# A change to a kernel

A Trainium2 kernel in raw Bass. Each change is traced through the code before it is run; then its result is given, and at the end why.

## The inputs

From the reference program:

~~~python
D_MODEL = 1024
BATCH = 1
SEQ = 512
DEPTH = 1
DEC_BATCH = 8
DEC_SEQ = 4
PAST_LEN = 1024
PAGE_SIZE = 128
HEAD_DIM = 64
N_HEADS = (D_MODEL // 2) // HEAD_DIM
H_KV = 2
GROUP = N_HEADS // H_KV
CMP_BLOCK = 32
CMP_STRIDE = 16
CMP_HIDDEN = 2 * HEAD_DIM
SEL_BLOCK = 64
TOP_N = 16
WINDOW = 512
D_CONV = D_MODEL // 2
CONV_WIDTH = 3
D_FF = 128 * ((8 * D_MODEL // 3 + 127) // 128)
N_BUCKETS = 32
MAX_DISTANCE = 128
Q_BLOCK = 64
N_SUB = 3
EPS = 1e-6
NEG_INF = -1e9
FORCE_BONUS = 1e3
IN_SIZES = (N_HEADS * HEAD_DIM, 2 * H_KV * HEAD_DIM, 2 * H_KV * HEAD_DIM, 2 * H_KV * HEAD_DIM,
            3 * N_HEADS, D_CONV, D_CONV, D_CONV, 2 * D_MODEL)
IN_WIDTH = sum(IN_SIZES)
kernel_name = "nsa_shortconv_macaron_adaln_step"
_drawn_inputs = setup_inputs
def setup_inputs(seed: int = 0) -> dict:
    key = jax.random.key(seed)
    ks = iter(jax.random.split(key, 32))
    nrm = lambda shape, scale: jax.random.normal(next(ks), shape, jnp.float32) * scale
    n_pages = PAST_LEN // PAGE_SIZE
    n_used = DEC_BATCH * n_pages
    n_phys = n_used + max(1, n_used // 4)
    win_buf = min(WINDOW, PAST_LEN)
    kv_row = (2, H_KV, HEAD_DIM)
    inputs = {
        "x_prompt": nrm((BATCH, SEQ, D_MODEL), 1.0),
        "x_sample": nrm((DEC_BATCH, DEC_SEQ, D_MODEL), 1.0),
        "cache_kv_cmp": nrm((DEPTH, n_phys, PAGE_SIZE) + kv_row, 1.0),
        "cache_kv_sel": nrm((DEPTH, n_phys, PAGE_SIZE) + kv_row, 1.0),
        "state_kv_win": nrm((DEPTH, DEC_BATCH, win_buf) + kv_row, 1.0),
        "state_conv": nrm((DEPTH, DEC_BATCH, CONV_WIDTH - 1, D_CONV), 1.0),
        "page_table": jax.random.permutation(next(ks), n_phys)[:n_used].reshape(DEC_BATCH, n_pages).astype(jnp.int32),
        "c_prompt": nrm((BATCH, D_MODEL), 1.0),
        "c_sample": nrm((DEC_BATCH, D_MODEL), 1.0),
        "w_ada": nrm((DEPTH, D_MODEL, N_SUB * 3 * D_MODEL), 0.5 * D_MODEL ** -0.5),
        "b_ada": nrm((DEPTH, N_SUB * 3 * D_MODEL), 0.02),
        "g_norm": 1.0 + nrm((DEPTH, N_SUB, D_MODEL), 0.05),
        "w_ffn1_gu": nrm((DEPTH, D_MODEL, 2 * D_FF), D_MODEL ** -0.5),
        "w_ffn1_down": nrm((DEPTH, D_FF, D_MODEL), D_FF ** -0.5),
        "w_ffn2_gu": nrm((DEPTH, D_MODEL, 2 * D_FF), D_MODEL ** -0.5),
        "w_ffn2_down": nrm((DEPTH, D_FF, D_MODEL), D_FF ** -0.5),
        "w_in": nrm((DEPTH, D_MODEL, IN_WIDTH), D_MODEL ** -0.5),
        "w_cmp1": nrm((DEPTH, 2, CMP_BLOCK, HEAD_DIM, CMP_HIDDEN), (CMP_BLOCK * HEAD_DIM) ** -0.5),
        "w_cmp2": nrm((DEPTH, 2, CMP_HIDDEN, HEAD_DIM), CMP_HIDDEN ** -0.5),
        "pe_cmp": nrm((DEPTH, 2, CMP_BLOCK, HEAD_DIM), 0.1),
        "w_conv": nrm((DEPTH, CONV_WIDTH, D_CONV), CONV_WIDTH ** -0.5),
        "w_nsa_out": nrm((DEPTH, N_HEADS * HEAD_DIM, D_MODEL), (N_HEADS * HEAD_DIM) ** -0.5),
        "w_conv_out": nrm((DEPTH, D_CONV, D_MODEL), D_CONV ** -0.5),
        "w_out": nrm((DEPTH, D_MODEL, D_MODEL), D_MODEL ** -0.5),
        "rel_bias": nrm((N_BUCKETS, N_HEADS), 0.5),
        "g_final": 1.0 + nrm((D_MODEL,), 0.05),
    }
    return inputs
def setup_inputs(seed=0):
    import zlib
    import numpy as np
    out = dict(_drawn_inputs(seed))
    spreads = {}
    factors = {'cache_kv_cmp': 7.028, 'cache_kv_sel': 8.0, 'pe_cmp': 8.0, 'rel_bias': 5.191}
    for name, (base, spread) in spreads.items():
        noise = np.random.default_rng([zlib.crc32(name.encode()), seed]).standard_normal(out[name].shape)
        drawn = base * np.exp(spread * noise) if base else spread * noise
        out[name] = __import__('jax').numpy.asarray(drawn.astype(out[name].dtype))
    for name, factor in factors.items():
        out[name] = (out[name] * factor).astype(out[name].dtype)
    return out
~~~

## The kernel

This version passes the check below. Parts that the changes do not touch are left out, as marked.

~~~python
from contextlib import ExitStack
import numpy as np
import concourse.bass as bass
from concourse import mybir
F32 = mybir.dt.float32
F32R = mybir.dt.float32r
I32 = mybir.dt.int32
ALU = mybir.AluOpType
ACT = mybir.ActivationFunctionType
AX = mybir.AxisListType
P = 128
D = 1024
KD = D // P
TP, NB, SQ = 512, 8, 4
TS = NB * SQ
T = TP + TS
HT = T // 2
PA = TP - HT
DFF = 2816
KF = DFF // P
HD, NH, GQ = 64, 8, 4
PAST, PAGE = 1024, 128
NPG = PAST // PAGE
NPHYS = 80
WIN = 512
NC = 63
NCP = 31
NSEL = 14
DC = 512
KC = DC // P
NMOD = 9
EPS = 1e-6
NEG = -1e9
LA = 1155
LW = WIN + SQ - 1
SEL_W = PAST + TS
WIN_W = WIN + TS
RAWS, SPLITS = 4, 2
DOWN_K = [(0, 6), (6, 6), (12, 5), (17, 5)]
OFF_Q, OFF_KV, OFF_GN, OFF_H, OFF_B, OFF_C, OFF_MG = 0, 512, 1280, 1304, 1816, 2328, 2840
U_GU1 = 0
U_DN1 = U_GU1 + 2 * KF
U_WIN = U_DN1 + 4 * KD
U_MGB = U_WIN + 23
U_MGA = U_MGB + 2 * KD
U_NSA = U_MGA + KD
U_OUT = U_NSA + KD
U_GU2 = U_OUT + KD
U_DN2 = U_GU2 + 2 * KF
U_END = U_DN2 + 4 * KD
O_GU1 = 3
O_DN1 = O_GU1 + 2 * KF
O_WIN = O_DN1 + KD
O_MGB = O_WIN + 23
O_NSA = O_MGB + 2 * KD
O_OUT = O_NSA + KD
O_GU2 = O_OUT + KD
O_DN2 = O_GU2 + 2 * KF
def unit_k(u):
    for base in (U_DN1, U_DN2):
        if base <= u < base + 4 * KD:
            return DOWN_K[(u - base) % 4][1]
    if U_MGB <= u < U_MGA:
        return 8 if (u - U_MGB) % 2 == 0 else 4
    return 4 if U_NSA <= u < U_OUT else 8
C_ID, C_J, C_M, C_X, C_JI, C_VAL, C_END = 0, 128, 256, 384, 448, 462, 463
V_BADA, V_G, V_GF, V_WC, V_PE, V_END = 0, 72, 96, 104, 116, 148
S_SEL, S_WIN, S_CMP, S_END = 0, SEL_W, SEL_W + WIN_W, SEL_W + WIN_W + NC
S_PARTS = [(S_CMP, S_END), (S_WIN, S_CMP), (S_SEL, S_WIN)]
def build(nc, d):
    with ExitStack() as ctx:
        def sb(stack, name, shape, dt=F32):
            return stack.enter_context(nc.sbuf_tensor(name, shape, dt))
        def sem(name):
            return ctx.enter_context(nc.semaphore(name))
        h = sb(ctx, "h", [P, KD, T])
        mods = sb(ctx, "mods", [P, 72, NMOD])
# ... lines 78 to 83 left out
        cst = sb(ctx, "cst", [P, C_END])
        ones = sb(ctx, "ones", [P, P])
        vec = sb(ctx, "vec", [P, V_END])
        kcT = sb(ctx, "kcT", [P, NB, NC])
        vc = sb(ctx, "vc", [NC, NB, P])
        peb = sb(ctx, "peb", [P, 2])
        sres = sb(ctx, "sres", [P, TS])
        ident = cst[:, C_ID:C_ID + P]
        s0 = ExitStack()
        w1 = sb(s0, "w1", [P, 2, 16, P])
        w2 = sb(s0, "w2", [P, 2, HD])
        ch = sb(s0, "ch", [P, 2, 2 * NPG, 8, 2, 2, 8])
# ... lines 96 to 98 left out
        Fsb = sb(s0, "Fsb", [NH, LA + LW])
        hank = sb(s0, "hank", [P, NH, 512])
        toep = sb(s0, "toep", [P, NH, 512])
        ada = sb(s0, "ada", [P, 2, KD, 512])
        cs = sb(s0, "cs", [P, KD, NMOD])
        csil = sb(s0, "csil", [P, KD, NMOD])
        ptab = sb(s0, "ptab", [1, NB * NPG], I32)
        s0.close()
        sr = ExitStack()
        raw = sb(sr, "raw", [P, RAWS, 8, P])
        wh = sb(sr, "wh", [P, SPLITS, 8, P], F32R)
        wl = sb(sr, "wl", [P, SPLITS, 8, P], F32R)
        uh = sb(sr, "uh", [P, KD, T], F32R)
        ul = sb(sr, "ul", [P, KD, T], F32R)
        hh = sb(sr, "hh", [P, KF, T], F32R)
        hl = sb(sr, "hl", [P, KF, T], F32R)
        sr.close()
        sa = ExitStack()
        toepg = sb(sa, "toepg", [P, GQ, 512])
        bsel = sb(sa, "bsel", [P, PAST])
        bwin = sb(sa, "bwin", [P, WIN])
# ... lines 120 to 170 left out
        PS = ctx.enter_context(nc.psum_tensor("PS", [P, 8, 512], F32))
        def out2(s):
            return PS[:, 2 * s:2 * s + 2, 0:HT]
        def halves(ap):
            return ap.rearrange("p (a t) -> p a t", a=2)
        def f(ap):
            return ap.bitcast(F32)
# ... lines 178 to 180 left out
        ch_in = [sem(f"ch_in{i}") for i in range(2)]
# ... lines 182 to 184 left out
        toep_out = sem("toep_out")
        x_in = sem("x_in")
        cond_in = sem("cond_in")
        ada_in = [sem(f"ada_in{i}") for i in range(2)]
        ada_used = sem("ada_used")
        ones_set = sem("ones_set")
        f_ready = sem("f_ready")
        f_copied = sem("f_copied")
        flip_ready = sem("flip_ready")
        flip_copied = sem("flip_copied")
        csil_ready = sem("csil_ready")
        ada_ready = sem("ada_ready")
        ada_copied = sem("ada_copied")
        mods_ready = sem("mods_ready")
        pe_ready = sem("pe_ready")
        pe_copied = sem("pe_copied")
        pre_ready = sem("pre_ready")
        hid_ready = sem("hid_ready")
        cmp_ready = sem("cmp_ready")
        cmp_copied = sem("cmp_copied")
        raw_in = [sem(f"raw_in{i}") for i in range(RAWS)]
# ... lines 206 to 283 left out
            def __init__(self, eng, s):
                self.eng, self.s, self.n = eng, s, 0
            def __call__(self, ins):
                self.n += 1
                ins.then_inc(self.s, 1)
                self.eng.wait_ge(self.s, self.n)
        block = ctx.enter_context(nc.Block())
        def sample_o(o, g, hb, q):
            t0 = TP + 16 * hb
            return o[64 * g:64 * g + 64, :, t0:t0 + 16].rearrange("p r (b q) -> p q r b", q=SQ)[:, q]
        def sample_psum(g, hb, q):
            src = PS[64 * g:64 * g + 64, 6 + hb, 0:P].rearrange("p (b h q) -> p q h b", b=4, h=NH)
            return src[:, SQ - 1 - q, 4 * g:4 * g + 4]
        def prompt_psum(g, u):
            return PS[64 * g:64 * g + 64, 6 + u % 2, :].rearrange("p (r q) -> p r q", r=GQ)
        JOBS = [(g, i, br) for g in range(2) for i in range(4) for br in range(3)]
# ... lines 300 to 302 left out
        def nkeys(i, br):
            return 8 * i + 7 if br == 0 else P * (i + 1)
        def toep_cols(i, br):
            c = 384 - P * i
            return slice(c + 31, c + 32 + 16 * (8 * i + 6), 16) if br == 0 else slice(c, 512)
        @block.sync
        def _(sp_):
            e = sp_
            e.dma_start(ptab[:, :], d["ptab"]).then_inc(ptab_in, 16)
            e.dma_start(w1[:, :, :, :], d["w1"]).then_inc(comp_in, 16)
            e.dma_start(w2[:, :, :], d["w2"]).then_inc(comp_in, 16)
            e.dma_start(vec[:, :], d["vec"]).then_inc(consts_in, 16)
            e.wait_ge(ptab_in, 16)
            def pages(t):
                for j in range(2 * NPG):
                    r = e.value_load(ptab[0:1, 16 * t + j:16 * t + j + 1], min_val=0, max_val=NPHYS - 1)
                    e.dma_start(ch[:, t % 2, j].rearrange("p a b c n -> p (a b c n)"),
                                d["cmp_pages"][bass.ds(r, 1)].rearrange("o p n -> (o p) n")
                                ).then_inc(ch_in[t % 2], 16)
            pages(0)
            e.dma_start(cst[:, :], d["cst"]).then_inc(consts_in, 16)
            e.dma_start(oneh[:, :], d["oneh"]).then_inc(bias_in, 16)
            e.dma_start(relx[:, :], d["relx"]).then_inc(bias_in, 16)
            e.dma_start(cs[:, :, :], d["cT"]).then_inc(cond_in, 16)
            pages(1)
            for j in range(2):
                e.dma_start(ada[:, j], d["w_ada"][j]).then_inc(ada_in[j], 16)
            e.dma_start(h[:, :, :], d["xT"]).then_inc(x_in, 16)
            e.wait_ge(f_copied, 4)
            e.dma_start(d["F"], Fsb[:, :]).then_inc(bias_out, 16)
            e.wait_ge(bias_out, 16)
            for hd in range(NH):
                e.dma_start(hank[:, hd, :], bass.AP(tensor=d["F"].tensor, offset=hd * (LA + LW) + 516,
                                                    ap=[[1, P], [1, 512]])).then_inc(hank_in, 16)
            for t in range(2, 4):
                e.wait_ge(pre_ready, 2 * (t - 1))
                pages(t)
            e.wait_ge(flip_copied, NH)
            e.dma_start(d["toep"], toep[:, :, :]).then_inc(toep_out, 16)
            with e.Fori(1, 9) as i:
                for j in range(2):
                    e.wait_ge(ada_used, 2 * i + j - 1)
                    e.dma_start(ada[:, j], d["w_ada"][bass.ds(2 * i + j, 1)].rearrange("o p k n -> (o p) k n")
                                ).then_inc(ada_in[j], 16)
            e.dma_start(d["win_old"], d["win_src"]).then_inc(win_sent, 16)
            e.wait_ge(ada_used, 18)
            e.wait_ge(cmp_ready, 1)
            e.wait_ge(toep_out, 16)
            def load(u, src, more=0):
                s = u % RAWS
                n = src.shape[-1] // P
                if u >= RAWS:
                    e.wait_ge(lo_ready, u - RAWS + 1 + more)
                e.dma_start(raw[:, s, 0:n, :].rearrange("p k m -> p (k m)"), src).then_inc(raw_in[s], 16)
            def row(ap, i):
                return ap[bass.ds(i, 1)].rearrange("o p n -> (o p) n")
            def ffn_loads(w_gu, w_dn, ug, ud):
                for u in range(4):
                    load(ug + u, w_gu[u])
                with e.Fori(0, KF // 2 - 1) as i:
                    for j in range(4):
                        load(ug + 4 + j, row(w_gu, 4 * i + 4 + j), 4 * i)
                with e.Fori(0, KD) as m:
                    for j, (k0, n) in enumerate(DOWN_K):
                        load(ud + j, row(w_dn, m)[:, k0 * P:(k0 + n) * P], 4 * m)
# ... lines 368 to 399 left out
            for b in range(4):
                r0 = 32 * b
                fd = d["F"].tensor
                L = LA + LW
# ... lines 404 to 411 left out
            for hb in range(2):
                for v in range(2):
                    for b in range(4):
# ... lines 415 to 417 left out
                        for j in range(NPG):
                            bj = (4 * hb + b) * NPG + j
                            r = e.value_load(d["ptab"][0:1, bj:bj + 1], min_val=0, max_val=NPHYS - 1)
                            e.dma_start(kv[:, b, j, :], d["sel_pages"][v][bass.ds(r, 1)].rearrange("o p n -> (o p) n")
                                        ).then_inc(kv_in[b], 16)
                        e.dma_start(kv[:, b, NPG:NPG + 4, :], d["win_tiles"][v, 4 * hb + b]).then_inc(kv_in[b], 16)
            e.wait_ge(p_evac, GQ * len(JOBS) // 2)
            e.dma_start(toepg[:, :, :], d["toep"][:, GQ:NH, :]).then_inc(toepg_in, 16)
            e.wait_ge(p_evac, GQ * len(JOBS))
            e.wait_ge(so_hi, 2)
# ... lines 428 to 438 left out
            e.wait_ge(gate_in, 24 * 16)
            e.wait_ge(toep_out, 16)
        @block.gpsimd
        def _(e):
            e.memset(ones[:, :], 1.0).then_inc(ones_set, 1)
            def sum_squares(n):
                e.memset(ssq[:, :], 0.0).then_inc(ssq_ready, 1)
                if n == 0:
                    e.wait_ge(x_in, 16)
                with e.Fori(0, KD) as k:
                    if n:
                        e.wait_ge(h_ready, 8 * (n - 1) + 1 + k)
                    e.wait_ge(ssq_ready, 9 * n + 1 + k)
                    e.tensor_tensor(sq[:, :], h[:, bass.ds(k, 1), :].rearrange("p o t -> p (o t)"),
                                    h[:, bass.ds(k, 1), :].rearrange("p o t -> p (o t)"), ALU.mult).then_inc(sq_ready, 1)
                    e.wait_ge(sq_ready, 8 * n + 1 + k)
                    e.tensor_tensor(ssq[:, :], ssq[:, :], sq[:, :], ALU.add).then_inc(ssq_ready, 1)
            def modulate_samples(n):
                for k in range(KD):
                    c = 8 * n + k
                    t3 = tmp[:, k % 2, TP:T].rearrange("p (b q) -> p b q", b=NB)
                    s3 = smod[:, k % 2, :].rearrange("p (b q) -> p b q", b=NB)
                    gain = mods[:, 24 * n + 8 + k, 1:NMOD].unsqueeze(2).broadcast_to([P, NB, SQ])
                    shift = mods[:, 24 * n + k, 1:NMOD].unsqueeze(2).broadcast_to([P, NB, SQ])
                    e.wait_ge(nt_ready, c + 1)
                    e.tensor_tensor(s3, t3, gain, ALU.mult).then_inc(ns_part, 1)
                    e.wait_ge(ns_part, c + 1)
                    e.tensor_tensor(t3, s3, shift, ALU.add).then_inc(ns_mod, 1)
            for n in range(4):
                if n > 0:
                    e.wait_ge(ssum_ready, n)
                sum_squares(n)
                if n == 0:
                    e.wait_ge(mods_ready, 1)
                if n < 3:
                    modulate_samples(n)
        @block.scalar
        def _(e):
            e.wait_ge(cond_in, 16)
            e.activation(csil[:, :, :], cs[:, :, :], ACT.Silu).then_inc(csil_ready, 1)
            e.wait_ge(pe_copied, 1)
            for t in range(4):
                for c in range(2):
                    e.wait_ge(pre_ready, 2 * t + c + 1)
                    pre = PS[:, 2 * (t % 2) + c, 1:257].rearrange("p (g b n) -> p g b n", g=2, b=2)
                    for g in range(2):
                        ins = e.activation(hid[:, c, g, 2 * t:2 * t + 2, 0:NC], pre[:, g, :, 0:NC],
                                           ACT.Gelu_apprx_tanh, bias=peb[:, c:c + 1])
                    ins.then_inc(hid_ready, 1)
            def split(u, more=0, nk=None):
                n = nk or unit_k(u)
                e.wait_ge(raw_in[u % RAWS], 16 * (u // RAWS + 1) + 4 * more)
                if u >= SPLITS:
                    e.wait_ge(unit_used, u - SPLITS + 1 + more)
                e.activation(wh[:, u % SPLITS, 0:n, :], raw[:, u % RAWS, 0:n, :], ACT.Copy).then_inc(hi_ready, 1)
            def root(n):
                e.wait_ge(ms_ready, n + 1)
                e.activation(rinv[:, :], rinv[:, :], ACT.Sqrt).then_inc(root_ready, 1)
            def norm(n, hi):
                root(n)
                def rounded(k):
                    e.wait_ge(nt_mod, 8 * n + k + 1)
                    e.wait_ge(ns_mod, 8 * n + k + 1)
                    e.activation(hi[:, k, :], tmp[:, k % 2, :], ACT.Copy).then_inc(u_hi, 1)
                for k in range(KD):
                    e.wait_ge(nt_ready, 8 * n + k + 1)
                    e.activation(tmp[:, k % 2, 0:TP], tmp[:, k % 2, 0:TP], ACT.Identity,
                                 scale=mods[:, 24 * n + 8 + k, 0:1], bias=mods[:, 24 * n + k, 0:1]).then_inc(nt_mod, 1)
                    if k:
                        rounded(k - 1)
                rounded(KD - 1)
            def ffn(ug, ud, og):
                def tile(fi, i=0, nk=None):
                    split(ug + 2 * fi + 2, 4 * i, nk)
                    e.wait_ge(unit_used, ug + 2 * fi + 1 + 4 * i)
                    e.activation(halves(sg[:, fi % 2, :]), out2(2 * (fi % 2)), ACT.Silu).then_inc(silu_ready, 1)
                    split(ug + 2 * fi + 3, 4 * i, nk)
                    e.wait_ge(psum_free, og + 2 * fi + 2 + 4 * i)
                    dst = hh[:, fi, :] if isinstance(i, int) else \
                        hh[:, bass.ds(2 * i + fi, 1), :].rearrange("p o t -> p (o t)")
                    e.activation(dst, tmp[:, fi % 2, :], ACT.Copy).then_inc(hid_hi, 1)
# ... lines 520 to 524 left out
            def down(ud):
                with e.Fori(0, KD - 1) as m:
                    for j in range(4):
                        split(ud + j + 2, 4 * m)
                for u in range(ud + 4 * KD - 2, ud + 4 * KD + 2):
                    if u < U_END:
                        split(u)
# ... lines 532 to 590 left out
            def p_exps(j):
                g, i, br = JOBS[j]
                n = nkeys(i, br)
                e.wait_ge(p_max, j + 1)
                for r in range(GQ):
                    e.activation(sp[:, j % 2, r, 0:n], sp[:, j % 2, r, 0:n], ACT.Exp,
                                 bias=stp[:, j % 2, 0, r:r + 1],
                                 accum_out=stp[:, j % 2, 1, r:r + 1]).then_inc(p_exp, 1)
            p_exps(0)
            for j, (g, i, br) in enumerate(JOBS):
# ... lines 601 to 608 left out
                if br == 2:
                    e.wait_ge(p_pv, TR0[j + 1])
                    e.activation(oh[64 * g:64 * g + 64, :, P * i:P * i + P], prompt_psum(g, j // 3),
                                 ACT.Copy).then_inc(po_hi, 1)
            split(U_NSA)
            split(U_NSA + 1)
            for m in range(KD):
                split(U_NSA + m + 2)
                e.wait_ge(m_ready, m + 1)
                e.activation(mh[:, m, :], tmp[:, m % 2, :], ACT.Copy).then_inc(m_hi, 1)
            for u in range(U_OUT + 2, U_OUT + KD + 2):
                split(u)
# ... lines 621 to 625 left out
        def _(e):
            chained = [0]
            def chain(ins):
                chained[0] += 1
                ins.then_inc(dchain, 1)
                e.wait_ge(dchain, chained[0])
            e.wait_ge(pe_ready, 1)
            e.tensor_copy(peb[:, :], PS[:, 7, 0:2]).then_inc(pe_copied, 1)
            for c in range(4):
                a, b = 512 * c, min(512 * c + 512, LA + LW)
                e.wait_ge(f_ready, c + 1)
                e.tensor_copy(Fsb[:, a:b], PS[0:NH, 4 + c % 2, 0:b - a]).then_inc(f_copied, 1)
            e.wait_ge(consts_in, 32)
            for hd in range(NH):
                e.wait_ge(flip_ready, hd + 1)
                e.tensor_copy(toep[:, hd, :], PS[:, 4 + hd % 2, :]).then_inc(flip_copied, 1)
            with e.Fori(0, 9) as i:
                for j in range(2):
                    e.wait_ge(ada_used, 2 * i + j + 1)
                    e.tensor_tensor(mods[:, bass.ds(8 * i + 4 * j, 4), :],
                                    PS[:, 6 + j, 0:4 * NMOD].rearrange("p (m c) -> p m c", m=4),
                                    vec[:, bass.ds(V_BADA + 8 * i + 4 * j, 4)].unsqueeze(2).broadcast_to([P, 4, NMOD]),
                                    ALU.add).then_inc(ada_copied, 1)
            e.wait_ge(ada_copied, 18)
            for n in range(3):
                gain = mods[:, 24 * n + 8:24 * n + 16, :]
                ins = e.scalar_tensor_tensor(
# ... lines 653 to 658 left out
            ins.then_inc(mods_ready, 1)
            e.wait_ge(cmp_ready, 1)
            e.tensor_copy(kcT[:, :, :], PS[:, 0, 0:NB * NC].rearrange("p (b n) -> p b n", b=NB))
            e.tensor_copy(vc[:, :, :], PS[0:NC, 1:3, :].rearrange("p a (b f) -> p (a b) f", b=4)
                          ).then_inc(psum_free, O_GU1)
            e.wait_ge(mods_ready, 1)
            e.wait_ge(toep_out, 16)
            def lo(u, more=0, nk=None):
                n = nk or unit_k(u)
                e.wait_ge(hi_ready, u + 1 + more)
                e.tensor_tensor(wl[:, u % SPLITS, 0:n, :], raw[:, u % RAWS, 0:n, :], f(wh[:, u % SPLITS, 0:n, :]),
                                ALU.subtract).then_inc(lo_ready, 1)
            def inv_root(n):
                e.wait_ge(ssum_ready, n + 1)
                e.tensor_scalar(halves(rinv[:, :]), out2(2), 1.0 / D, EPS, ALU.mult, ALU.add).then_inc(ms_ready, 1)
                e.wait_ge(root_ready, n + 1)
                e.reciprocal(rinv[:, :], rinv[:, :]).then_inc(rinv_ready, 1)
                e.wait_ge(rinv_ready, n + 1)
            def norm(n, hi, low):
                inv_root(n)
                def scaled(k):
                    e.tensor_tensor(tmp[:, k % 2, :], h[:, k, :], rinv[:, :], ALU.mult).then_inc(nt_ready, 1)
# ... lines 681 to 706 left out
                def tile(fi, i=0):
                    lo(ug + 2 * fi + 2, 4 * i)
                    e.wait_ge(silu_ready, KF * n + fi + 1 + 2 * i)
                    e.wait_ge(unit_used, ug + 2 * fi + 2 + 4 * i)
                    e.tensor_tensor(halves(tmp[:, fi % 2, :]), halves(sg[:, fi % 2, :]), out2(2 * (fi % 2) + 1),
                                    ALU.mult).then_inc(psum_free, 2)
                    lo(ug + 2 * fi + 3, 4 * i)
                    e.wait_ge(hid_hi, KF * n + fi + 1 + 2 * i)
                    at = slice(fi, fi + 1) if isinstance(i, int) else bass.ds(2 * i + fi, 1)
                    e.tensor_tensor(hl[:, at, :].rearrange("p o t -> p (o t)"), tmp[:, fi % 2, :],
                                    f(hh[:, at, :].rearrange("p o t -> p (o t)")), ALU.subtract).then_inc(hid_lo, 1)
                    e.wait_ge(hid_lo, KF * n + fi + 1 + 2 * i)
# ... lines 719 to 937 left out
        def _(e):
# ... lines 939 to 947 left out
            for c in range(4):
                a, b = 512 * c, min(512 * c + 512, LA + LW)
                if c >= 2:
                    e.wait_ge(f_copied, c - 1)
                mm(PS[0:NH, 4 + c % 2, 0:b - a], relx[:, :], oneh[:, a:b], start=True, stop=True).then_inc(f_ready, 1)
            def compress(t):
                e.wait_ge(ch_in[t % 2], 16 * 2 * NPG * (t // 2 + 1))
                for c in range(2):
                    if t >= 2:
                        e.wait_ge(hid_ready, 2 * (t - 2) + c + 1)
                    for m in range(2):
                        for lp in range(8):
                            ins = mm(PS[:, 2 * (t % 2) + c, 1 - m:257 - m].rearrange("p (g j n) -> p g j n", g=2, n=8),
                                     w1[:, c, 8 * m + lp, :],
                                     ch[:, t % 2, :, lp, c, :, :].rearrange("p j g n -> p g j n"),
                                     start=(m + lp == 0), stop=(m == 1 and lp == 7), skip_group_check=True)
                    ins.then_inc(pre_ready, 1)
            compress(0)
            compress(1)
            e.wait_ge(hank_in, 16 * NH)
            e.wait_ge(f_copied, 4)
            for hd in range(NH):
                if hd >= 2:
                    e.wait_ge(flip_copied, hd - 1)
                mm(PS[:, 4 + hd % 2, :], cst[:, C_J:C_J + P], hank[:, hd, :], start=True, stop=True).then_inc(flip_ready, 1)
            compress(2)
            compress(3)
            e.wait_ge(hid_ready, 8)
            for g in range(2):
                mm(PS[64 * g:64 * g + 64, 0, 0:NB * NC].rearrange("p (b n) -> p b n", b=NB), w2[:, 0, :],
                   hid[:, 0, g, :, 0:NC], start=True, stop=True)
            for b in range(NB):
                for g in range(2):
                    c0 = (b % 4) * P + 64 * g
                    ins = mm(PS[0:NC, 1 + b // 4, c0:c0 + HD], hid[:, 1, g, b, 0:NC], w2[:, 1, :], start=True, stop=True)
            ins.then_inc(cmp_ready, 1)
            e.wait_ge(csil_ready, 1)
            e.wait_ge(pe_copied, 1)
            def ada_products(i, j, first):
                e.wait_ge(ada_in[j], 16 + 16 * i)
                if not first:
                    e.wait_ge(ada_copied, 2 * i + j - 1)
                for mt in range(4):
                    for k in range(KD):
                        ins = mm(PS[:, 6 + j, NMOD * mt:NMOD * mt + NMOD], ada[:, j, k, P * mt:P * mt + P],
                                 csil[:, k, :], start=(k == 0), stop=(k == KD - 1))
                ins.then_inc(ada_used, 1)
            ada_products(0, 0, True)
            ada_products(0, 1, True)
            with e.Fori(1, 9) as i:
                ada_products(i, 0, False)
                ada_products(i, 1, False)
            def unit(u, slot, xh, xl, k0, first, last, more=0, ready=None):
                n = unit_k(u)
                o = out2(slot)
                e.wait_ge(lo_ready, u + 1 + more)
                for k in range(n):
                    if ready is not None:
                        e.wait_ge(ready[0], ready[1] + k0 + k + 1)
                    for w, x in ((wh, xh), (wh, xl), (wl, xh)):
                        for a in range(2):
                            ins = mm(o[:, a, :], w[:, u % SPLITS, k, :], x[:, k0 + k, HT * a:HT * a + HT],
                                     start=(first and k == 0 and w is wh and x is xh),
                                     stop=(last and k == n - 1 and w is wl))
                ins.then_inc(unit_used, 1)
            def norm_sum(n):
                e.wait_ge(ssq_ready, 9 * n + 9)
                for a in range(2):
                    ins = mm(out2(2)[:, a, :], ones[:, :], ssq[:, HT * a:HT * a + HT], start=True, stop=True)
                ins.then_inc(ssum_ready, 1)
            def ffn(ug, og, n, nn):
                def tile(fi, i=0, ready=None):
                    e.wait_ge(psum_free, og + 2 * fi - 2 + 4 * i)
                    unit(ug + 2 * fi, 2 * (fi % 2), uh, ul, 0, True, True, 4 * i, ready)
                    unit(ug + 2 * fi + 1, 2 * (fi % 2) + 1, uh, ul, 0, True, True, 4 * i)
                tile(0, 0, (u_lo, 8 * nn))
                tile(1)
                with e.Fori(0, KF // 2 - 1) as i:
                    tile(2, i)
                    tile(3, i)
            def down(ud, od, n):
                def tile(m, i=0, ready=None):
                    e.wait_ge(psum_free, od + m - 1 + 2 * i)
                    for j, (k0, nk) in enumerate(DOWN_K):
                        unit(ud + 4 * m + j, m % 2, hh, hl, k0, j == 0, j == 3, 8 * i, ready)
                tile(0, 0, (hid_lo, KF * n))
                tile(1)
                with e.Fori(0, KD // 2 - 1) as i:
                    tile(2, i)
                    tile(3, i)
# ... lines 1038 to 1125 left out
            def p_score(j):
                g, i, br = JOBS[j]
                n = nkeys(i, br)
                half = slice(64 * g, 64 * g + 64)
                keys = kcp[half, 0:n] if br == 0 else kT[half, br, 0:n]
                for r in range(GQ):
                    if j:
                        e.wait_ge(p_evac, GQ * (j - 1) + r + 1)
                    mm(PS[:, r, 0:n], qT[half, r, P * i:P * i + P], keys, start=True, stop=True).then_inc(p_scores, 1)
# ... lines 1135 to 1139 left out
                def turn(tr):
                    kt = tr - TR0[j]
                    if tr >= 2:
                        e.wait_ge(p_trc, tr - 1)
                    for r in range(GQ):
                        if kt == 0:
                            e.wait_ge(p_prob, GQ * j + r + 1)
                        ins = e.transpose(PS[0:n, 4 + tr % 2, P * r:P * r + P], sp[:, j % 2, r, P * kt:P * kt + n], ident)
                    ins.then_inc(p_tr, 1)
# ... lines 1149 to 1176 left out
def _bucket(n):
    n = np.maximum(n, 0)
    nf = np.maximum(n, 1).astype(np.float32)
    large = 16 + (np.log(nf / np.float32(16)) / np.float32(np.log(8.0)) * np.float32(16)).astype(np.int32)
    return np.where(n < 16, n, np.minimum(large, 31))
def _constants():
    cst = np.zeros((P, C_END), np.float32)
    cst[:, C_ID:C_ID + P] = np.eye(P)
    cst[:, C_J:C_J + P] = np.eye(P)[::-1]
    row = np.arange(P)
# ... lines 1187 to 1190 left out
        cst[:, C_X + TS * hb:C_X + TS * hb + TS] = np.where(b[None, :] == 4 * hb + row[:, None] // 32, 0.0, NEG)
    cst[:, C_JI:C_JI + NSEL] = np.arange(1, NSEL + 1)
    cst[:, C_VAL] = row >= 31
    oneh = np.zeros((33, LA + LW), np.float32)
    dist = np.concatenate([1027 - np.arange(LA), 515 - np.arange(LW)])
    seen = (dist >= 0) & ((np.arange(LA + LW) < LA) | (dist < WIN))
    oneh[np.where(seen, _bucket(dist), 32), np.arange(LA + LW)] = 1.0
    return cst, oneh
_OUTS = {
# ... lines 1200 to 1202 left out
_SCRATCH = {"F": (NH, LA + LW), "toep": (P, NH, 512), "gscr": (24, TS)}
def _tiles(w, cols=P):
    k, n = w.shape
    return np.ascontiguousarray(w.reshape(k // P, P, n // cols, cols).transpose(2, 1, 0, 3)).reshape(n // cols, P, -1)
def _layout(x_prompt, x_sample, cache_kv_cmp, cache_kv_sel, state_kv_win, state_conv, page_table, c_prompt, c_sample,
            w_ada, b_ada, g_norm, w_ffn1_gu, w_ffn1_down, w_ffn2_gu, w_ffn2_down, w_in, w_cmp1, w_cmp2, pe_cmp,
            w_conv, w_nsa_out, w_conv_out, w_out, rel_bias, g_final):
    def fm(x):
        return np.ascontiguousarray(x.reshape(x.shape[0], -1, P).transpose(2, 1, 0))
    def gate_value(w):
        t = _tiles(w)
        return np.ascontiguousarray(t.reshape(2, KF, P, -1).transpose(1, 0, 2, 3)).reshape(2 * KF, P, -1)
    cst, oneh = _constants()
    w = w_in[0]
    blocks = [np.concatenate([w[:, 64 * r:64 * r + 64], w[:, 256 + 64 * r:320 + 64 * r]], 1) for r in range(4)]
    blocks += [w[:, OFF_KV + P * j:OFF_KV + P * j + P] for j in range(6)]
    blocks += [w[:, OFF_GN:OFF_GN + P]]
    for ct in range(KC):
        blocks += [w[:, o + P * ct:o + P * ct + P] for o in (OFF_C, OFF_H, OFF_B)]
    blocks += [w[:, OFF_MG + D + P * m:OFF_MG + D + P * m + P] for m in range(KD)]
    blocks += [w[:, OFF_MG + P * m:OFF_MG + P * m + P] for m in range(KD)]
    no = w_nsa_out[0].reshape(2, 4, HD, D).transpose(1, 0, 2, 3).reshape(DC, D)
    cmp_pages = cache_kv_cmp[0].reshape(NPHYS, 8, 8, 2, 2, 2, HD)
    cmp_pages = cmp_pages.transpose(0, 3, 6, 2, 4, 5, 1).reshape(NPHYS, P, 256)
    sel = cache_kv_sel[0].reshape(NPHYS, PAGE, 2, P)
    win = state_kv_win[0].reshape(NB, 4, P, 2, P)
    w1 = w_cmp1[0].reshape(2, 16, P, P).transpose(2, 0, 1, 3)
    vec = np.concatenate([b_ada[0].reshape(72, P), g_norm[0].reshape(24, P), g_final.reshape(8, P),
                          w_conv[0].reshape(12, P), pe_cmp[0].reshape(32, P)]).T
    a = {
        "ptab": page_table.reshape(1, -1),
        "w1": w1, "w2": w_cmp2[0].transpose(1, 0, 2), "vec": vec, "cst": cst, "oneh": oneh,
        "relx": np.concatenate([rel_bias, np.full((1, NH), NEG, np.float32)]),
        "cmp_pages": cmp_pages,
        "sel_pages": np.stack([sel[:, :, 0].transpose(0, 2, 1), sel[:, :, 1]]),
        "win_tiles": np.stack([win[:, :, :, 0].transpose(0, 3, 1, 2), win[:, :, :, 1].transpose(0, 2, 1, 3)]),
        "win_src": state_kv_win[0].reshape(NB, WIN, 256)[:, SQ:],
        "cT": fm(np.concatenate([c_prompt, c_sample])),
        "xT": fm(np.concatenate([x_prompt[0], x_sample.reshape(TS, D)])),
        "convT": state_conv[0].reshape(NB, 2, KC, P).transpose(3, 2, 0, 1),
        "w_ada": _tiles(w_ada[0], 512).reshape(18, P, KD, 512),
        "w_gu1": gate_value(w_ffn1_gu[0]), "w_dn1": _tiles(w_ffn1_down[0]),
        "w_gu2": gate_value(w_ffn2_gu[0]), "w_dn2": _tiles(w_ffn2_down[0]),
        "w_in": np.stack([_tiles(b)[0] for b in blocks]),
        "w_no": _tiles(no), "w_co": _tiles(w_conv_out[0]), "w_out": _tiles(w_out[0]),
    }
    return {k: np.ascontiguousarray(v) for k, v in a.items()}
def _results(r):
    y = r["yT"].transpose(2, 0, 1).reshape(T, D)
    kv = r["kvT"].reshape(3, 2, 2, HD, T).transpose(0, 4, 1, 2, 3)
    kvp = [kv[j, :TP][None, None] for j in range(3)]
    kvs = [kv[j, TP:].reshape(1, NB, SQ, 2, 2, HD) for j in range(3)]
    old = r["win_old"].reshape(1, NB, WIN - SQ, 2, 2, HD)
    win_s = np.concatenate([old, kvs[2]], axis=2)
    conv_p = r["conv_p"].transpose(2, 1, 0).reshape(1, 1, 2, DC)
    conv_s = r["conv_s"].transpose(2, 3, 1, 0).reshape(NB, SQ, DC)[None, :, SQ - 2:]
    out = (y[:TP][None], y[TP:].reshape(NB, SQ, D), kvp[0], kvp[1], kvp[2], conv_p, kvs[0], kvs[1], win_s, conv_s)
    return tuple(np.ascontiguousarray(x) for x in out)
def _program(nc, arrays):
    d = {}
    for name, a in arrays.items():
        d[name] = nc.dram_tensor("in_" + name, a.shape, mybir.dt.from_np(a.dtype), kind="ExternalInput").ap()
    for name, shape in _OUTS.items():
        d[name] = nc.dram_tensor("out_" + name, shape, F32, kind="ExternalOutput").ap()
    for name, shape in _SCRATCH.items():
        d[name] = nc.dram_tensor("scr_" + name, shape, F32, kind="Internal").ap()
    build(nc, d)
def kernel(**inputs):
    import concourse.bacc as _bacc
    from concourse.bass_utils import run_bass_kernel_spmd as _run
    nc = _bacc.Bacc("TRN2", target_bir_lowering=False, num_devices=1)
    arrays = _layout(**{k: np.asarray(v) for k, v in inputs.items()})
    _program(nc, arrays)
    r = _run(nc, [{"in_" + k: v for k, v in arrays.items()}], core_ids=[0])
    return _results({k: r.results[0]["out_" + k] for k in _OUTS})
~~~

## The check

Each version is built for the chip and then run in the instruction-level simulator with its race detector on. The run must end, and the outputs must be finite and agree with the reference within bounds. A version can fail by a data race, a semaphore race, a deadlock, NaN or inf, wrong values, a read of memory that it has not written, or a refusal by the build. The simulator fills memory that was never written with NaN and refuses most reads of bytes that still belong to an earlier tile.

## Change 1, to the kernel above

~~~diff
--- before.py
+++ after.py
@@ -36,6 +36,8 @@
 SEL_W = PAST + TS
 WIN_W = WIN + TS
 RAWS, SPLITS = 4, 2
+ADAS = 3
+NADA = 18
 DOWN_K = [(0, 6), (6, 6), (12, 5), (17, 5)]
 OFF_Q, OFF_KV, OFF_GN, OFF_H, OFF_B, OFF_C, OFF_MG = 0, 512, 1280, 1304, 1816, 2328, 2840
 U_GU1 = 0
@@ -63,7 +65,7 @@
     if U_MGB <= u < U_MGA:
         return 8 if (u - U_MGB) % 2 == 0 else 4
     return 4 if U_NSA <= u < U_OUT else 8
-C_ID, C_J, C_M, C_X, C_JI, C_VAL, C_END = 0, 128, 256, 384, 448, 462, 463
+C_ID, C_J, C_M, C_X, C_JI, C_VAL, C_SUM, C_END = 0, 128, 256, 384, 448, 462, 463, 472
 V_BADA, V_G, V_GF, V_WC, V_PE, V_END = 0, 72, 96, 104, 116, 148
 S_SEL, S_WIN, S_CMP, S_END = 0, SEL_W, SEL_W + WIN_W, SEL_W + WIN_W + NC
 S_PARTS = [(S_CMP, S_END), (S_WIN, S_CMP), (S_SEL, S_WIN)]
@@ -88,7 +90,10 @@
         vc = sb(ctx, "vc", [NC, NB, P])
         peb = sb(ctx, "peb", [P, 2])
         sres = sb(ctx, "sres", [P, TS])
+        ptab = sb(ctx, "ptab", [1, NB * NPG], I32)
         ident = cst[:, C_ID:C_ID + P]
+        sr0 = ExitStack()
+        raw = sb(sr0, "raw", [P, RAWS, 8, P])
         s0 = ExitStack()
         w1 = sb(s0, "w1", [P, 2, 16, P])
         w2 = sb(s0, "w2", [P, 2, HD])
@@ -99,13 +104,12 @@
         Fsb = sb(s0, "Fsb", [NH, LA + LW])
         hank = sb(s0, "hank", [P, NH, 512])
         toep = sb(s0, "toep", [P, NH, 512])
-        ada = sb(s0, "ada", [P, 2, KD, 512])
+        ada = sb(s0, "ada", [P, ADAS, KD, 512])
+        part = sb(s0, "part", [P, 2, 512])
         cs = sb(s0, "cs", [P, KD, NMOD])
-        csil = sb(s0, "csil", [P, KD, NMOD])
-        ptab = sb(s0, "ptab", [1, NB * NPG], I32)
+        csil = sb(s0, "csil", [P, KD, 32])
         s0.close()
         sr = ExitStack()
-        raw = sb(sr, "raw", [P, RAWS, 8, P])
         wh = sb(sr, "wh", [P, SPLITS, 8, P], F32R)
         wl = sb(sr, "wl", [P, SPLITS, 8, P], F32R)
         uh = sb(sr, "uh", [P, KD, T], F32R)
@@ -113,6 +117,7 @@
         hh = sb(sr, "hh", [P, KF, T], F32R)
         hl = sb(sr, "hl", [P, KF, T], F32R)
         sr.close()
+        sr0.close()
         sa = ExitStack()
         toepg = sb(sa, "toepg", [P, GQ, 512])
         bsel = sb(sa, "bsel", [P, PAST])
@@ -185,15 +190,17 @@
         toep_out = sem("toep_out")
         x_in = sem("x_in")
         cond_in = sem("cond_in")
-        ada_in = [sem(f"ada_in{i}") for i in range(2)]
+        ada_in = [sem(f"ada_in{i}") for i in range(ADAS)]
         ada_used = sem("ada_used")
         ones_set = sem("ones_set")
         f_ready = sem("f_ready")
         f_copied = sem("f_copied")
         flip_ready = sem("flip_ready")
         flip_copied = sem("flip_copied")
+        csil_zero = sem("csil_zero")
         csil_ready = sem("csil_ready")
-        ada_ready = sem("ada_ready")
+        part_ready = sem("part_ready")
+        part_copied = sem("part_copied")
         ada_copied = sem("ada_copied")
         mods_ready = sem("mods_ready")
         pe_ready = sem("pe_ready")
@@ -308,46 +315,54 @@
         @block.sync
         def _(sp_):
             e = sp_
+            page_regs = [e.alloc_register(f"page{j}") for j in range(NPG)]
             e.dma_start(ptab[:, :], d["ptab"]).then_inc(ptab_in, 16)
             e.dma_start(w1[:, :, :, :], d["w1"]).then_inc(comp_in, 16)
             e.dma_start(w2[:, :, :], d["w2"]).then_inc(comp_in, 16)
             e.dma_start(vec[:, :], d["vec"]).then_inc(consts_in, 16)
             e.wait_ge(ptab_in, 16)
             def pages(t):
-                for j in range(2 * NPG):
-                    r = e.value_load(ptab[0:1, 16 * t + j:16 * t + j + 1], min_val=0, max_val=NPHYS - 1)
-                    e.dma_start(ch[:, t % 2, j].rearrange("p a b c n -> p (a b c n)"),
-                                d["cmp_pages"][bass.ds(r, 1)].rearrange("o p n -> (o p) n")
-                                ).then_inc(ch_in[t % 2], 16)
+                if t >= 2:
+                    e.wait_ge(pre_ready, 2 * (t - 1))
+                for j0 in range(0, 2 * NPG, NPG):
+                    e.load(page_regs, ptab[0:1, 16 * t + j0:16 * t + j0 + NPG])
+                    for j in range(NPG):
+                        r = e.snap(page_regs[j], min_val=0, max_val=NPHYS - 1)
+                        e.dma_start(ch[:, t % 2, j0 + j].rearrange("p a b c n -> p (a b c n)"),
+                                    d["cmp_pages"][bass.ds(r, 1)].rearrange("o p n -> (o p) n")
+                                    ).then_inc(ch_in[t % 2], 16)
+            def ada_load(l):
+                if l >= ADAS:
+                    e.wait_ge(part_ready, l - ADAS + 1)
+                e.dma_start(ada[:, l % ADAS], d["w_ada"][l]).then_inc(ada_in[l % ADAS], 16)
             pages(0)
+            e.dma_start(cs[:, :, :], d["cT"]).then_inc(cond_in, 16)
             e.dma_start(cst[:, :], d["cst"]).then_inc(consts_in, 16)
             e.dma_start(oneh[:, :], d["oneh"]).then_inc(bias_in, 16)
             e.dma_start(relx[:, :], d["relx"]).then_inc(bias_in, 16)
-            e.dma_start(cs[:, :, :], d["cT"]).then_inc(cond_in, 16)
+            ada_load(0)
             pages(1)
-            for j in range(2):
-                e.dma_start(ada[:, j], d["w_ada"][j]).then_inc(ada_in[j], 16)
-            e.dma_start(h[:, :, :], d["xT"]).then_inc(x_in, 16)
+            ada_load(1)
+            ada_load(2)
             e.wait_ge(f_copied, 4)
             e.dma_start(d["F"], Fsb[:, :]).then_inc(bias_out, 16)
             e.wait_ge(bias_out, 16)
             for hd in range(NH):
                 e.dma_start(hank[:, hd, :], bass.AP(tensor=d["F"].tensor, offset=hd * (LA + LW) + 516,
                                                     ap=[[1, P], [1, 512]])).then_inc(hank_in, 16)
-            for t in range(2, 4):
-                e.wait_ge(pre_ready, 2 * (t - 1))
-                pages(t)
+            e.dma_start(h[:, :, :], d["xT"]).then_inc(x_in, 16)
+            for g in range(1, 4):
+                if g < 3:
+                    pages(g + 1)
+                for l in range(ADAS * g, ADAS * g + ADAS):
+                    ada_load(l)
             e.wait_ge(flip_copied, NH)
             e.dma_start(d["toep"], toep[:, :, :]).then_inc(toep_out, 16)
-            with e.Fori(1, 9) as i:
-                for j in range(2):
-                    e.wait_ge(ada_used, 2 * i + j - 1)
-                    e.dma_start(ada[:, j], d["w_ada"][bass.ds(2 * i + j, 1)].rearrange("o p k n -> (o p) k n")
-                                ).then_inc(ada_in[j], 16)
+            for u in range(RAWS):
+                e.dma_start(raw[:, u, :, :].rearrange("p k m -> p (k m)"), d["w_gu1"][u]).then_inc(raw_in[u], 16)
+            for l in range(4 * ADAS, NADA):
+                ada_load(l)
             e.dma_start(d["win_old"], d["win_src"]).then_inc(win_sent, 16)
-            e.wait_ge(ada_used, 18)
-            e.wait_ge(cmp_ready, 1)
-            e.wait_ge(toep_out, 16)
             def load(u, src, more=0):
                 s = u % RAWS
                 n = src.shape[-1] // P
@@ -357,8 +372,9 @@
             def row(ap, i):
                 return ap[bass.ds(i, 1)].rearrange("o p n -> (o p) n")
             def ffn_loads(w_gu, w_dn, ug, ud):
-                for u in range(4):
-                    load(ug + u, w_gu[u])
+                if ug:
+                    for u in range(4):
+                        load(ug + u, w_gu[u])
                 with e.Fori(0, KF // 2 - 1) as i:
                     for j in range(4):
                         load(ug + 4 + j, row(w_gu, 4 * i + 4 + j), 4 * i)
@@ -440,6 +456,7 @@
             e.wait_ge(toep_out, 16)
         @block.gpsimd
         def _(e):
+            e.memset(csil[:, :, :], 0.0).then_inc(csil_zero, 1)
             e.memset(ones[:, :], 1.0).then_inc(ones_set, 1)
             def sum_squares(n):
                 e.memset(ssq[:, :], 0.0).then_inc(ssq_ready, 1)
@@ -475,7 +492,13 @@
         @block.scalar
         def _(e):
             e.wait_ge(cond_in, 16)
-            e.activation(csil[:, :, :], cs[:, :, :], ACT.Silu).then_inc(csil_ready, 1)
+            e.wait_ge(csil_zero, 1)
+            e.activation(csil[:, :, 0:NMOD], cs[:, :, :], ACT.Silu).then_inc(csil_ready, 1)
+            def copy_part(l, more=0):
+                e.wait_ge(part_ready, l + 1 + more)
+                if l >= 2:
+                    e.wait_ge(ada_used, l - 1 + more)
+                e.activation(part[:, l % 2, :], PS[:, 6 + l % 2, :], ACT.Copy).then_inc(part_copied, 1)
             e.wait_ge(pe_copied, 1)
             for t in range(4):
                 for c in range(2):
@@ -485,6 +508,10 @@
                         ins = e.activation(hid[:, c, g, 2 * t:2 * t + 2, 0:NC], pre[:, g, :, 0:NC],
                                            ACT.Gelu_apprx_tanh, bias=peb[:, c:c + 1])
                     ins.then_inc(hid_ready, 1)
+                for l in range(ADAS * t, ADAS * t + ADAS):
+                    copy_part(l)
+            for l in range(4 * ADAS, NADA):
+                copy_part(l)
             def split(u, more=0, nk=None):
                 n = nk or unit_k(u)
                 e.wait_ge(raw_in[u % RAWS], 16 * (u // RAWS + 1) + 4 * more)
@@ -635,18 +662,21 @@
                 a, b = 512 * c, min(512 * c + 512, LA + LW)
                 e.wait_ge(f_ready, c + 1)
                 e.tensor_copy(Fsb[:, a:b], PS[0:NH, 4 + c % 2, 0:b - a]).then_inc(f_copied, 1)
+            def add_bias(l):
+                c0 = 64 * (l % 2)
+                e.wait_ge(ada_used, l + 1)
+                e.tensor_tensor(mods[:, 4 * l:4 * l + 4, :],
+                                PS[:, 5, c0:c0 + 4 * NMOD].rearrange("p (m c) -> p m c", m=4),
+                                vec[:, V_BADA + 4 * l:V_BADA + 4 * l + 4].unsqueeze(2).broadcast_to([P, 4, NMOD]),
+                                ALU.add).then_inc(ada_copied, 1)
             e.wait_ge(consts_in, 32)
-            for hd in range(NH):
-                e.wait_ge(flip_ready, hd + 1)
-                e.tensor_copy(toep[:, hd, :], PS[:, 4 + hd % 2, :]).then_inc(flip_copied, 1)
-            with e.Fori(0, 9) as i:
-                for j in range(2):
-                    e.wait_ge(ada_used, 2 * i + j + 1)
-                    e.tensor_tensor(mods[:, bass.ds(8 * i + 4 * j, 4), :],
-                                    PS[:, 6 + j, 0:4 * NMOD].rearrange("p (m c) -> p m c", m=4),
-                                    vec[:, bass.ds(V_BADA + 8 * i + 4 * j, 4)].unsqueeze(2).broadcast_to([P, 4, NMOD]),
-                                    ALU.add).then_inc(ada_copied, 1)
-            e.wait_ge(ada_copied, 18)
+            for l in range(NADA):
+                if l == 2 * ADAS - 1:
+                    for hd in range(NH):
+                        e.wait_ge(flip_ready, hd + 1)
+                        e.tensor_copy(toep[:, hd, :], PS[:, 4, :]).then_inc(flip_copied, 1)
+                add_bias(l)
+            e.wait_ge(ada_copied, NADA)
             for n in range(3):
                 gain = mods[:, 24 * n + 8:24 * n + 16, :]
                 ins = e.scalar_tensor_tensor(
@@ -962,16 +992,45 @@
                                      ch[:, t % 2, :, lp, c, :, :].rearrange("p j g n -> p g j n"),
                                      start=(m + lp == 0), stop=(m == 1 and lp == 7), skip_group_check=True)
                     ins.then_inc(pre_ready, 1)
+            def partial(l):
+                e.wait_ge(ada_in[l % ADAS], 16 * (l // ADAS + 1))
+                if l >= 2:
+                    e.wait_ge(part_copied, l - 1)
+                for k in range(KD):
+                    q = k % 4
+                    ins = mm(PS[32 * q:32 * q + 32, 6 + l % 2, :], csil[:, k, :], ada[:, l % ADAS, k, :],
+                             start=(k < 4), stop=(k >= 4), skip_group_check=True)
+                ins.then_inc(part_ready, 1)
+            def total(l):
+                e.wait_ge(part_copied, l + 1)
+                if l >= 2:
+                    e.wait_ge(ada_copied, l - 1)
+                for mt in range(4):
+                    c0 = 64 * (l % 2) + NMOD * mt
+                    ins = mm(PS[:, 5, c0:c0 + NMOD], part[:, l % 2, P * mt:P * mt + P],
+                             cst[:, C_SUM:C_SUM + NMOD], start=True, stop=True)
+                ins.then_inc(ada_used, 1)
+            def condition(g):
+                for l in range(ADAS * g, ADAS * g + ADAS):
+                    partial(l)
+                    if l:
+                        total(l - 1)
+            e.wait_ge(csil_ready, 1)
+            e.wait_ge(pe_copied, 1)
+            e.wait_ge(f_copied, 4)
             compress(0)
+            condition(0)
             compress(1)
+            condition(1)
             e.wait_ge(hank_in, 16 * NH)
-            e.wait_ge(f_copied, 4)
             for hd in range(NH):
-                if hd >= 2:
-                    e.wait_ge(flip_copied, hd - 1)
-                mm(PS[:, 4 + hd % 2, :], cst[:, C_J:C_J + P], hank[:, hd, :], start=True, stop=True).then_inc(flip_ready, 1)
+                if hd:
+                    e.wait_ge(flip_copied, hd)
+                mm(PS[:, 4, :], cst[:, C_J:C_J + P], hank[:, hd, :], start=True, stop=True).then_inc(flip_ready, 1)
             compress(2)
+            condition(2)
             compress(3)
+            condition(3)
             e.wait_ge(hid_ready, 8)
             for g in range(2):
                 mm(PS[64 * g:64 * g + 64, 0, 0:NB * NC].rearrange("p (b n) -> p b n", b=NB), w2[:, 0, :],
@@ -981,22 +1040,9 @@
                     c0 = (b % 4) * P + 64 * g
                     ins = mm(PS[0:NC, 1 + b // 4, c0:c0 + HD], hid[:, 1, g, b, 0:NC], w2[:, 1, :], start=True, stop=True)
             ins.then_inc(cmp_ready, 1)
-            e.wait_ge(csil_ready, 1)
-            e.wait_ge(pe_copied, 1)
-            def ada_products(i, j, first):
-                e.wait_ge(ada_in[j], 16 + 16 * i)
-                if not first:
-                    e.wait_ge(ada_copied, 2 * i + j - 1)
-                for mt in range(4):
-                    for k in range(KD):
-                        ins = mm(PS[:, 6 + j, NMOD * mt:NMOD * mt + NMOD], ada[:, j, k, P * mt:P * mt + P],
-                                 csil[:, k, :], start=(k == 0), stop=(k == KD - 1))
-                ins.then_inc(ada_used, 1)
-            ada_products(0, 0, True)
-            ada_products(0, 1, True)
-            with e.Fori(1, 9) as i:
-                ada_products(i, 0, False)
-                ada_products(i, 1, False)
+            condition(4)
+            condition(5)
+            total(NADA - 1)
             def unit(u, slot, xh, xl, k0, first, last, more=0, ready=None):
                 n = unit_k(u)
                 o = out2(slot)
@@ -1191,6 +1237,7 @@
         cst[:, C_X + TS * hb:C_X + TS * hb + TS] = np.where(b[None, :] == 4 * hb + row[:, None] // 32, 0.0, NEG)
     cst[:, C_JI:C_JI + NSEL] = np.arange(1, NSEL + 1)
     cst[:, C_VAL] = row >= 31
+    cst[:, C_SUM:C_SUM + NMOD] = row[:, None] % 32 == np.arange(NMOD)[None, :]
     oneh = np.zeros((33, LA + LW), np.float32)
     dist = np.concatenate([1027 - np.arange(LA), 515 - np.arange(LW)])
     seen = (dist >= 0) & ((np.arange(LA + LW) < LA) | (dist < WIN))
@@ -1270,7 +1317,8 @@
 def kernel(**inputs):
     import concourse.bacc as _bacc
     from concourse.bass_utils import run_bass_kernel_spmd as _run
-    nc = _bacc.Bacc("TRN2", target_bir_lowering=False, num_devices=1)
+    nc = _bacc.Bacc("TRN2", target_bir_lowering=False, num_devices=1,
+                     dynamic_dma_scratch_size=1024)
     arrays = _layout(**{k: np.asarray(v) for k, v in inputs.items()})
     _program(nc, arrays)
     r = _run(nc, [{"in_" + k: v for k, v in arrays.items()}], core_ids=[0])
~~~

### Trace

**1. The diff, in order.**
- `ADAS = 3`, `NADA = 18`. `cst` grows by nine columns at `C_SUM` = 463.
- `ptab` moves to the outer stack. `raw` moves below `s0`. `ada` gets three slots, `part` [P,2,512] is new, and `csil` is widened to 32 columns.
- Semaphores: `ada_in[3]`, `csil_zero`, `part_ready`, `part_copied`. `ada_ready` goes.
- Sync: pages through eight registers, `ada_load`, early `raw` loads of units 0 to 3. The waits on `ada_used` 18, `cmp_ready` 1 and `toep_out` before the loads go.
- GpSimd zeroes `csil`.
- Scalar: Silu into nine columns, and `copy_part` from banks 6 and 7.
- Vector: `add_bias` reads bank 5. Flips are copied from bank 4 only.
- Tensor: `partial` in banks 6/7, `total` in bank 5, flips in bank 4. `ada_products` goes with its `ada_copied` waits.
- DMA scratch is cut to 1024 bytes.

**2. Does the arithmetic hold?** `partial` computes `csil[:, k, :]` (M = 32) against 512 columns, into `PS[32 * q:32 * q + 32, 6 + l % 2, :]`. k = 0..3 start quadrants 0..3, and k = 4..7 add to them. The Trainium skill's page on PSUM gives a start flag's zero region as the bank times the quadrants written, so four starts in one bank leave each other alone. Rows 9 to 31 of each quadrant come from `csil` columns set by the memset; Silu waits on `csil_zero`. `total` contracts the 128 partitions with `row % 32 == column`, giving the sum of the four quadrants for each of nine conditions. Tile l fills `mods[:, 4l:4l+4]`; l = 17 ends at 72. Values are right.

**3. Do the `ada` and `part` rings hold?** Slot l%3: load 3 waits `part_ready` 1, load 17 waits 15, so the previous reader has finished. `partial(17)` waits `ada_in[2]` at 16·6 = 96, the sixth load of slot 2. `copy_part(2)` waits `ada_used` 1 (`total(0)`), and `partial(2)` waits `part_copied` 1. Copy 17 waits `ada_used` 16, meaning `total(15)`. The rings close.

**4. Can it deadlock?** `condition(0)` needs ada 0..2, all issued before the sync wait on `f_copied` 4, and Tensor itself has passed its F products by then. `condition(1)` needs ada 3..5, which wait `part_ready` 1..3. Vector runs `add_bias` 0..4 and then the flips; `total(4)` is the last product of `condition(1)`, just before the flips. `total(5)` follows in `condition(2)`. Pages 3 wait `pre_ready` 4, given by `compress(1)`. Ada 12 waits `part_ready` 10, from `condition(3)`. Gelu t = 3 comes after copy 8, which needs `ada_used` 7, that is `total(6)`, inside `condition(2)`. No cycle appears.

**5. Memory overlays.** `wh` and `wl` take 16384 bytes, the place of `w1`. `split(0)` comes after `copy_part(17)`, which waited `part_ready` 18, later on Tensor than every `compress`. `uh` is written after `nt_mod`, behind Vector's `cmp_ready` and `toep_out` waits. `raw` overlaps nothing in `s0`, so its early loads meet no reader. The later sync `load(4)` waits `lo_ready`. Space grows by about 38 KiB in `s0` against the scratch cut; the total includes unprinted tiles and cannot be formed exactly.

**6. Constants.** `total(0)` reads `C_SUM`. Tensor's opening waits are partly left out, so the `consts_in` wait there is not judged.

**7. Bank 5 between `total` and `add_bias`.** `total(l)` waits `ada_copied` l−1, so `add_bias(l-2)` is done. `add_bias(l-1)` reads bank 5 at the other 64-column offset, and nothing orders it against `total(l)`. Usually `partial(l+1)` lies between. At the end it does not: `condition(5)` ends with `partial(17)`, `total(16)`, then `total(17)` waits `part_copied` 18 and `ada_copied` 16. `add_bias(16)` may be reading bank 5 in all quadrants at that moment. The Trainium skill's PSUM page says different columns of one bank and quadrant still collide. The bytes are disjoint, so this is a bank conflict and not an overlap.

**8. Who next writes bank 5?** `norm_sum(0)` writes `out2(2)`, which is `PS[:, 4:6, 0:272]`. In bank 5 that covers columns 0 to 271, including 0:36 and 64:100, the inputs of `add_bias(16)` and `add_bias(17)`. Its printed wait is `e.wait_ge(ssq_ready, 9 * n + 9)`, i.e. 9.
- Does `ssq_ready` carry Vector's progress? GpSimd's `sum_squares(0)` waits `x_in` and its own semaphores. Its `mods_ready` wait comes after the sum. `h` is loaded after `f_copied` 4, far before tile 16.
- Does Tensor's own history? Its last Vector wait here is `ada_copied` 16 in `total(17)`, covering `add_bias(15)`. `part_copied` 18 comes from Scalar, whose last wait that matters is `ada_used` 16; this says nothing of `add_bias(16)` or (17).
- `add_bias(17)` starts only after `ada_used` 18, the increment of `total(17)` itself, so Tensor is free to run on to `norm_sum(0)` while it reads.

**9. How was it closed before?** The removed code put the ada products in banks 6 and 7. Banks 4 and 5 had held the flips, whose copies precede Vector's bias additions; Tensor's `ada_copied` waits therefore covered them. Banks 6 and 7 were then reused only in `tile(1)`, behind `psum_free`. The move to bank 5 takes that cover away. The call site of `norm_sum(0)` is in left-out lines that the diff does not alter; the printed function holds no such wait.

**10. Remaining place.** Bank 4's last flip copy precedes `add_bias(5)`, which Tensor has waited for. Banks 6 and 7 are covered by `part_copied` 18.

**11. Weighing.** Rings, values and progress hold. Two unordered bank 5 pairs remain. `total(17)` against `add_bias(16)` is a conflict by bank only. `norm_sum(0)` against `add_bias(17)` overlaps in bytes and lacks an ordering wait on any schedule. The forecast is a data race in PSUM bank 5, before any wrong output is compared.

Verdict before the run: it fails with a data race (chance of passing: 14 in 100).

### Result

The version failed with a data race.

~~~text
PsumBankConflict: PSUM bank conflict (core 0): DVE READ(PS) and the earlier PE WRITE(PS) both use PSUM bank 5, partitions 0-31, and nothing orders them: the earlier instruction is PE instruction #99 and engine DVE is only synchronized with PE instructions through #88.
Prior Instruction I-6552 :  PE Matmult out=[dt.float32@PS_set+2642:[[4096, 128], [1, 9]]] in=[dt.float32@cst_set+463:[[472, 128], [1, 9]], dt.float32@part_set+768:[[1024, 128], [1, 128]]] start_tensor_calc=True stop_tensor_calc=True tile_size=(128, 128) tile_position=(0, 0) 
Current Instruction I-4697 : DVE TensorTensor wait:S[ada_used]>=1 out=[dt.float32@mods_set:[[648, 128], [1, 36]]] in=[dt.float32@PS_set+2560:[[4096, 128], [1, 36]], dt.float32@vec_set:[[148, 128], [1, 4], [0, 9]]] op=AluOpType.add  update:S[ada_copied]++1
~~~

## Trying a fix

Step 7 found it, at l=1 rather than its l=17: offset 2642 = 5*512 + 64 + 18 is `total(1)`, mt = 2; the read at 2560, waiting `ada_used` 1, is `add_bias(0)`. Each `total` must follow the previous `add_bias`; step 8's `norm_sum(0)` must follow `add_bias(17)`.

~~~diff
--- before.py
+++ after.py
@@ -1004,6 +1004,6 @@
             def total(l):
                 e.wait_ge(part_copied, l + 1)
-                if l >= 2:
-                    e.wait_ge(ada_copied, l - 1)
+                if l:
+                    e.wait_ge(ada_copied, l)
                 for mt in range(4):
                     c0 = 64 * (l % 2) + NMOD * mt
@@ -1044,4 +1044,5 @@
             condition(5)
             total(NADA - 1)
+            e.wait_ge(ada_copied, NADA)
             def unit(u, slot, xh, xl, k0, first, last, more=0, ready=None):
                 n = unit_k(u)
~~~

`total(l)` now follows `add_bias(l-1)`, and Tensor leaves conditioning only after `add_bias(17)`, so both bank 5 pairs are ordered. No cycle arises: `total(5)` needs `ada_copied` 5, given before Vector's flips, and `total(6)` needs 6, after flips Tensor has already issued. The waits add no storage. The remaining risk is a second fault in left-out lines or in the moved buffers, which this early stop could have hidden. Chance of passing: 85 in 100.

The patched version passed the check.

The run confirms that the reported bank 5 pair is ordered; the patched version was not run on a chip. The patch cures that fault and keeps the change. It gives up the overlap of `total(l)` with `add_bias(l-1)`. The last hunk was not tested alone: whether `norm_sum(0)` lacked a wait rests on left-out lines. The column alternation by `c0` stays, though the new wait makes it unnecessary.

## Why change 1 failed

The rule is the message's and that of the Trainium skill's PSUM page: two engines that access one bank and quadrant at the same time collide even at disjoint columns, with an error and mostly wrong read data. The replaced code alternated between banks 6 and 7, so a wait lagging two tiles was enough; in one bank the wait has to cover the tile just before. A chip would be harmed if the accesses overlapped in time (not run).

The trace in hindsight. The forecast of the trace was right. Step 7 decided it: "nothing orders it against `total(l)`". It then placed the danger at the end, but the reported pair comes at the start; the `partial(2)` that lies between `total(0)` and `total(1)` waits on nothing from Vector.

Step 11 is false in "Two unordered bank 5 pairs remain". By the printed waits, `total(l)` against `add_bias(l-1)` is open for l = 1 to 17 except 5, where the flip waits order it: 16 pairs. Step 7's "nothing orders it", said of every l, is false for that one.

Step 8's "Tensor is free to run on to `norm_sum(0)`" and step 11's "lacks an ordering wait on any schedule" both rested on the left-out call site of `norm_sum(0)`. The patched version waits for `ada_copied` 18 there in any case, so its pass does not show whether that pair was open; an unprinted wait may order it.

Step 5's "about 38 KiB" is 37636 bytes, 36.8 KiB, with `raw` and the new `cst` columns counted, which are not in `s0`.

To carry over. When a ring that alternated between two PSUM banks is folded into column halves of one bank, check that each matmul is ordered, by its own wait or an earlier one, after the other engine's read of the immediately preceding tile where the two share a quadrant, starting from the first trips.
